# A change to a kernel

A Trainium2 kernel in Tile. Each change is traced through the code before it is run; then its result is given, and at the end why.

## The inputs

From the reference program:

~~~python
D_MODEL = 2048
BATCH = 1
SEQ = 512
DEPTH = 1
N_MIXERS = 4
PLE_DIM = 256
EPS = 1e-6
BLOCK = 128
SWA_HEADS = 32
SWA_KV_HEADS = 4
SWA_HEAD_DIM = 64
SWA_GROUP = SWA_HEADS // SWA_KV_HEADS
SWA_WIDTH = SWA_HEADS * SWA_HEAD_DIM
SWA_KV_WIDTH = SWA_KV_HEADS * SWA_HEAD_DIM
WINDOW = 128
REL_BUCKETS = 32
REL_MAX_DIST = 128
CONV_WIDTH = D_MODEL
CONV_TAPS = 3
SSM_WIDTH = D_MODEL
SSM_GROUP = 16
SSM_STATE = 64
SSM_GROUPS = SSM_WIDTH // SSM_GROUP
DT_MIN = 1e-3
DT_MAX = 1e-1
FOX_HEADS = 32
FOX_HEAD_DIM = 64
FOX_WIDTH = FOX_HEADS * FOX_HEAD_DIM
kernel_name = 'hybrid_swa_conv_s5_fox_trunk'
~~~

The reference program's inputs, by name, type and shape:

~~~text
x: float32 [1, 512, 2048]
p: float32 [1, 1, 512, 256]
norm_g: float32 [1, 2048]
final_g: float32 [2048]
rel_bias: float32 [32, 32]
swa_w_in: float32 [1, 2048, 4608]
swa_w_out: float32 [1, 2048, 2048]
swa_sinks: float32 [1, 32]
conv_w_in: float32 [0, 2048, 8192]
conv_kernel: float32 [0, 3, 2048]
conv_w_out: float32 [0, 2048, 2048]
ssm_w_in: float32 [0, 2048, 4096]
ssm_lam_re: float32 [0, 128, 64]
ssm_lam_im: float32 [0, 128, 64]
ssm_log_dt: float32 [0, 128]
ssm_b_re: float32 [0, 128, 64, 16]
ssm_b_im: float32 [0, 128, 64, 16]
ssm_c_re: float32 [0, 128, 16, 64]
ssm_c_im: float32 [0, 128, 16, 64]
ssm_d: float32 [0, 2048]
ssm_w_glu: float32 [0, 2048, 4096]
ssm_b_glu: float32 [0, 4096]
ssm_w_out: float32 [0, 2048, 2048]
fox_w_in: float32 [0, 2048, 8192]
fox_w_fg: float32 [0, 2048, 32]
fox_b_fg: float32 [0, 32]
fox_w_out: float32 [0, 2048, 2048]
ple_proj: float32 [1, 256, 2048]
ple_norm: float32 [1, 2048]
ple_gate: float32 [1, 2048, 2048]
~~~

## The kernel

This version passes the check below. Parts that the changes do not touch are left out, as marked.

~~~python
from contextlib import ExitStack
from functools import partial as partial_of
import numpy as np
import concourse.bass as bass
import concourse.tile as tile
from concourse import mybir
from concourse.masks import make_identity
from concourse._compat import with_exitstack
F32 = mybir.dt.float32
F32R = mybir.dt.float32r
AF = mybir.ActivationFunctionType
ALU = mybir.AluOpType
AX = mybir.AxisListType
PSUM = bass.MemoryType.PSUM
D = 2048
S = 512
P = 128
KC = D // P
NB = S // P
HEADS = 32
KVH = 4
HD = 64
PAIRS = HEADS // 2
GROUP = HEADS // KVH
HB = P // 2
QB = P // GROUP
STEP = 2 * QB
STEPS = S // STEP
BUCKETS = 32
MAX_DIST = 128
WINDOW = 128
PLE = 256
EPS = 1e-6
MASKED = -3.0e38
TOEP = 384
WARM = 34
PAD = 32
def bucket_of(dist):
    exact = BUCKETS // 2
    d = np.maximum(dist, 1).astype(np.float32)
    large = exact + (
        np.log(d / exact) / np.log(MAX_DIST / exact) * (BUCKETS - exact)
    ).astype(np.int32)
    large = np.minimum(large, BUCKETS - 1)
    return np.where(dist < exact, dist, large).astype(np.int32)
@with_exitstack
def trunk_kernel(ctx: ExitStack, tc: tile.TileContext, a: dict):
    nc = tc.nc
    def pool(name, bufs=1, **kw):
        return ctx.enter_context(tc.tile_pool(name=name, bufs=bufs, **kw))
    ctx.enter_context(tc.manual_schedule(engines={mybir.EngineType.PE, mybir.EngineType.SP}))
    const = pool("const")
    psum = pool("psum", bufs=2, space=PSUM)
    banks_s = ExitStack()
    others = {"s": banks_s.enter_context(tc.tile_pool(name="psum_s", bufs=2, space=PSUM))}
    const.tile([P, PAD], F32, name="pad")
    pn = const.tile([P, KC], F32, name="pn")
    whole = pool("whole", bufs=4)
    wpool = pool("wpool", bufs=3)
    acts = pool("acts", bufs=KC // 2)
    mid = ExitStack()
    more = mid.enter_context(tc.tile_pool(name="more", bufs=KC // 2))
    def quarter(name):
        return whole.tile([P, 4, S], F32, tag="quarter", name=name)
    def bank(name, tag):
        return others.get(tag, psum).tile([P, 512], F32, tag=tag, name=name)
    WE = 1024
    class Weights:
        def __init__(self):
            self.srcs, self.raw, self.made, self.open = [], [], [], []
        def add(self, src):
            self.srcs.append(src)
        def load(self, upto):
            for i in range(len(self.raw), upto):
                self.raw.append(wpool.tile([P, WE], F32, tag="wraw", name=f"wraw{i}"))
                nc.sync.dma_start(self.raw[i], self.srcs[i])
        def high(self):
            i = len(self.made)
            self.load(min(i + 3, len(self.srcs)))
            hi, lo = (wpool.tile([P, WE], F32R, tag=f"w{v}", name=f"w{v}{i}") for v in ("hi", "lo"))
            nc.scalar.copy(hi, self.raw[i])
            self.made.append(tuple(t.rearrange("p (k c) -> p k c", k=8) for t in (hi, lo)))
            self.open.append((lo, self.raw[i], hi))
        def low(self):
            lo, raw, hi = self.open.pop(0)
            nc.vector.tensor_sub(lo, raw, hi.bitcast(F32))
        def split(self):
            self.high()
            self.low()
    W = Weights()
    def mm3(ps, sh, sl, mh, ml, first, last, more=False):
        nc.tensor.matmul(ps, sh, mh, start=first, stop=False, skip_group_check=more)
        nc.tensor.matmul(ps, sh, ml, start=False, stop=False, skip_group_check=more)
        nc.tensor.matmul(ps, sl, mh, start=False, stop=last, skip_group_check=more)
    sinkb = const.tile([P, KVH], F32, name="sinkb")
    ident = const.tile([P, P], F32, name="ident")
    make_identity(nc, ident)
    kvq = mid.enter_context(tc.tile_pool(name="kvq", bufs=1))
    rb = kvq.tile([P, S], F32, name="rb")
    pre = ExitStack()
    start_pool = pre.enter_context(tc.tile_pool(name="start", bufs=3))
    w0s = {0: start_pool.tile([P, 768], F32, tag="w0", name="w0_0")}
    nc.scalar.dma_start(w0s[0][:, 512:], a["w_first"][0][:, 512:])
    warm = const.tile([P, 1], F32, name="warm")
    nc.vector.memset(warm, 1.0)
    nc.scalar.activation(warm, warm, AF.Sqrt)
    ones = nc.const_aps.tensor(1.0, [P, P], mybir.dt.bfloat16)
    warm_ps = bank("warm_ps", "p")
    for _ in range(WARM):
# ... lines 110 to 114 left out
    rstd1 = const.tile([P, NB], F32, name="rstd1")
    ssq1 = const.tile([P, NB], F32, name="ssq1")
    def run(gen):
        for _ in gen:
            pass
    def rsqrt_mean(out, ssq, n, nm):
        w = out.shape[-1]
        ms = const.tile([P, w], F32, name=f"ms_{nm}")
        rt = const.tile([P, w], F32, name=f"rt_{nm}")
        y = const.tile([P, w], F32, name=f"y_{nm}")
        t = const.tile([P, w], F32, name=f"t_{nm}")
# ... lines 126 to 140 left out
    for k in range(KC):
        both = start_pool.tile([P, 2, 768], F32R, tag="w0s", name=f"w0s{k}")
        wh, wl = both[:, 0], both[:, 1]
        xg = start_pool.tile([P, S + 1], F32, tag="xr", name=f"xr{k}")
        nc.sync.dma_start(xg, a["xT"][k * P : (k + 1) * P, :])
        xr, g1 = xg[:, :S], xg[:, S:]
        w0 = w0s[0] if k == 0 else start_pool.tile([P, 768], F32, tag="w0", name=f"w0_{k}")
# ... lines 148 to 151 left out
        h = room.tile([P, S], F32R, tag="ah", name=f"xh{k}")
        l = room.tile([P, S], F32R, tag="al", name=f"xl{k}")
# ... lines 154 to 202 left out
    def evac_q(c, ps):
        kv, u = divmod(c, 4)
        for n in range(2):
            if u == 0:
                raw_q[kv, n] = kvq.tile([P, 4, S // 2], F32, tag="rawq", name=f"rawq{kv}_{n}", bufs=3)
            here = slice(n * (S // 2), (n + 1) * (S // 2))
            nc.vector.tensor_mul(raw_q[kv, n][:, u], ps[:, here], rb[:, here])
    def make_q(n, e, lo):
        kv, b = divmod(n, NB)
        if (e, lo) == (0, False):
            Q[n] = kvq.tile([P, P // QB, GROUP, QB], F32R, tag="q", name=f"q{n}", bufs=2)
        q = Q[n]
        halves = slice(0, 64), slice(64, 128)
        src = raw_q[kv, b // 2][:, :, b % 2 * P : b % 2 * P + P].rearrange("p u (g q) -> p g u q", q=QB)
        at = q.rearrange("p g (u e) q -> p g u e q", e=2)
        if not lo:
            nc.scalar.copy(at[halves[e], :, :, e], src[halves[e]])
        else:
            nc.vector.tensor_sub(at[halves[1 - e], :, :, e], src[halves[e]], at[halves[e], :, :, e].bitcast(F32))
    for c in range(2):
        evac_q(c, q_ps[c])
    kt = [kvq.tile([P, S], F32, name=f"kt{t}") for t in range(2)]
    K = {}
    def scaled_key(t):
        nc.vector.scalar_tensor_tensor(
            out=kt[t], in0=kt_ps[t], scalar=HD ** -0.5, in1=rb, op0=ALU.mult, op1=ALU.mult
        )
    def make_key(h, lo):
        t, e = divmod(h, 2)
        if not lo:
            K[h] = kvq.tile([P, 2, S], F32R, tag="k", name=f"k{h}", bufs=2)
        k = K[h]
        same = slice(64 * e, 64 * e + 64)
        for o in (slice(0, 64), slice(64, 128)):
            if not lo:
                nc.scalar.copy(k[o, 0], kt[t][same])
            else:
                nc.vector.tensor_sub(k[o, 1], kt[t][same], k[same, 0].bitcast(F32))
    heads = lambda v: v.rearrange("p (h d) -> p h d", h=KVH)
    V = [kvq.tile([P, KVH, 2, HD], F32R, name=f"V{t}") for t in range(NB)]
    def split(dst, v):
        nc.scalar.copy(dst[:, :, 0, :], heads(v))
        nc.vector.tensor_sub(dst[:, :, 1, :], heads(v), dst[:, :, 0, :].bitcast(F32))
# ... lines 246 to 264 left out
    for b in range(exact, BUCKETS):
        d = np.nonzero(bk == b)[0]
        if len(d):
            lo, n = P - 1 + int(d.min()), len(d)
            nc.gpsimd.tensor_copy(tvec[:, lo : lo + n], relb[:, b : b + 1].to_broadcast([HEADS, n]))
    tdram = tc.dram_tile([HEADS, TOEP], F32, name="tdram")
    nc.gpsimd.dma_start(tdram, tvec)
    pre.close()
    banks_s.close()
    spsum = mid.enter_context(tc.tile_pool(name="psum_w", bufs=1, space=PSUM))
    apool = mid.enter_context(tc.tile_pool(name="attn", bufs=1, reuse_waits="tile"))
    U, T, PT, O, gates, biases = {}, {}, {}, {}, {}, {}
    DV = apool.tile([P, NB - 1, 2, KVH * 2 * HD], F32R, name="DV")
    diffs = {}
    def make_diff(n):
        if n == 1:
            diffs["all"] = quarter("diffs").rearrange("p k t -> p (k t)")
        w = KVH * HD
        v = values[0] if n == 3 else diffs["all"][:, 3 * S + (n - 1) * w : 3 * S + n * w]
        lower, upper = slice(0, HB), slice(HB, P)
        nc.gpsimd.tensor_sub(v[lower], values[n][lower], values[n - 1][lower])
        nc.gpsimd.tensor_sub(v[upper], values[n - 1][upper], values[n][upper])
        dst = diffs["all"][:, (n - 1) * S : n * S].bitcast(F32R)
        split(dst.rearrange("p (h l d) -> p h l d", h=KVH, l=2), v)
    def spread_diff(n):
        src = diffs["all"][:, (n - 1) * S : n * S]
        for b in range(2):
            for o in range(2):
                nc.sync.dma_start(DV[HB * o : HB * o + HB, n - 1, b].bitcast(F32), src[HB * b : HB * b + HB])
    def first_chores(i):
        if i == 0:
            for n in range(1, NB):
                make_diff(n)
        if 1 <= i < NB:
            split(V[i], values[i])
            spread_diff(i)
    def load_bias(kv):
        biases[kv] = apool.tile([P, P + HB], F32, tag="bias", name=f"bias{kv}", bufs=2)
        for h in range(GROUP):
            src = bass.AP(
                tensor=tdram.tensor, offset=tdram.offset + (GROUP * kv + h) * TOEP + HB, ap=[[1, QB], [1, P + HB]]
            )
            nc.sync.dma_start(biases[kv][QB * h : QB * h + QB], src)
    def where(i):
        kv, j = divmod(i, STEPS)
        g, half = divmod(j, 2)
        return kv, j, g, 2 * half
    def scores(i):
        kv, j, g, s = where(i)
        if j == 8 and kv + 1 < KVH:
            load_bias(kv + 1)
        key = K[kv]
        q = Q[i // 4]
        s_ps = SP[i] = spsum.tile([P, 2, S], F32, tag="w", name=f"s{i}")
        n = (HB, P)[g] if g < 2 else P + QB
        for u in range(2):
            st = q[:, (2 * i + u) % (P // QB)].rearrange("p h q -> p (h q)")
            first = 0 if g < 2 else (g - 2) * HB + (s + u) * QB
            nc.tensor.matmul(s_ps[:, u, : 2 * n], st, key[:, :, first : first + n], start=True, stop=True)
    SP = {}
    def place(i):
# ... lines 326 to 328 left out
        t = T[i] = apool.tile([P, 2, 4 + P + HB], F32, tag="t", name=f"t{i}", bufs=4)
# ... lines 330 to 340 left out
    def views(i):
        t, odd = T[i], where(i)[2] % 2
        return (t[:, :, 65:194], t[:, :, 65:193]) if odd else (t[:, :, 0:129], t[:, :, 1:129])
    def biased(i):
        kv, j, g, s = where(i)
        odd = g % 2
        n = (HB, P)[g] if g < 2 else P + QB
        t, s_ps, bias = T[i], SP.pop(i), biases[kv][:, ::-1]
        seen, pr = views(i)
        if g < 2:
# ... lines 351 to 365 left out
        sm = SM[i] = apool.tile([P, 8], F32, tag="sm", name=f"sm{i}", bufs=4)
        nc.vector.tensor_reduce(sm[:, 0:2], seen, axis=AX.X, op=ALU.max, negate=True)
    SM = {}
    def exps(i):
        seen, sm = views(i)[0], SM[i]
        for u in range(2):
            su = seen[:, u, :]
            nc.scalar.activation(su, su, AF.Exp, bias=sm[:, u : u + 1], accum_out=sm[:, 2 + u : 3 + u])
    def inverse(i):
        nc.vector.reciprocal(SM[i][:, 4:6], SM[i][:, 2:4])
    def shares(i):
        pr, sm = views(i)[1], SM.pop(i)
        for u in range(2):
            nc.scalar.mul(pr[:, u], pr[:, u], sm[:, 4 + u : 5 + u])
    def turn(i):
        pr = views(i)[1]
        T.pop(i)
        pt = PT[i] = bank(f"pt{i}", "t")[:, :256]
        for u in range(2):
            nc.tensor.transpose(pt[:, u * P : (u + 1) * P], pr[:, u, :], ident)
    def high(i):
        r = R[i] = apool.tile([P, 2, 256], F32R, tag="r", name=f"r{i}", bufs=2)
        nc.scalar.copy(r[:, 0], PT[i])
    R = {}
    def low(i):
# ... lines 391 to 394 left out
        if g >= 2:
            own = apool.tile([P, 256], F32R, tag="own", name=f"own{i}", bufs=2)
# ... lines 397 to 407 left out
    def weigh(i):
# ... lines 409 to 411 left out
        if j == 0:
            U[kv] = apool.tile([P, 4, S], F32, tag="u", name=f"u{kv}", bufs=2)
# ... lines 414 to 418 left out
        for low in range(2):
            nc.tensor.matmul(out, first, r[:, low], start=low == 0, stop=own is None and low == 1)
        if own is not None:
            nc.tensor.matmul(
                out, DV[:, n - 1, b, kv * 2 * HD : (kv + 1) * 2 * HD], own, start=False, stop=True
            )
    sides = [(slice(0, 64), slice(64, 128)), (slice(64, 128), slice(0, 64))]
    TMP = {}
    def cross(i):
        kv, j, g, s = where(i)
        if s:
            tmp = TMP[i] = apool.tile([P, 4, 4, QB], F32, tag="tmp", name=f"tmp{i}", bufs=1)
            for e, (o, x) in enumerate(sides):
                nc.scalar.copy(tmp[o], O[kv][x, :, :, e, :])
    def merge(i):
        kv, j, g, s = where(i)
        if s:
            tmp, ops = TMP.pop(i), O[kv]
            dst = U[kv][:, :, g * HB : (g + 1) * HB].rearrange("p u (g q) -> p g u q", q=QB)
            for e, (o, x) in enumerate(sides):
                nc.vector.tensor_add(dst[o], ops[o, :, :, e, :], tmp[o])
        if j == STEPS - 1:
            for c in range(4 * kv, 4 * kv + 4):
                weighed.add(c)
                if c in open_gates:
                    due.append(c)
    weighed, open_gates, due = set(), set(), []
    ah, al = {}, {}
    def gate_value():
        c = due.pop(0)
        src = gates[c // 4][:, c % 4, :]
        nc.vector.scalar_tensor_tensor(
            out=src, in0=src, scalar=0.5, in1=U[c // 4][:, c % 4], op0=ALU.mult, op1=ALU.mult
        )
    def evac_gate(c, ps):
        if c % 4 == 0:
            gates[c // 4] = quarter(f"gate{c // 4}")
        g = gates[c // 4][:, c % 4, :]
        nc.vector.tensor_mul(g, ps, rb)
        nc.scalar.activation(ps, g, AF.Tanh, scale=0.5)
        def rest():
            nc.vector.scalar_tensor_tensor(out=g, in0=ps, scalar=1.0, in1=g, op0=ALU.add, op1=ALU.mult)
            open_gates.add(c)
            if c in weighed:
                due.append(c)
        fill.append((None, rest))
    fill = []
    def blk(t):
        return slice(t * P, (t + 1) * P)
    rooms = []
    ORDER_OUT, ORDER_PLE = (1, 7, 2, 6, 5, 3, 4), (2, 7, 1, 6, 5, 3, 4)
    summed, copies, adds = {}, [], []
    def block(nm, r, c, jj, m):
        return a[nm][2 * (c - 1) + jj, 4 * (r - 1) + m]
    SUMS = [("w_out", 7), ("w_out", 5), ("w_out", 6), ("ple_gate", 7), ("ple_gate", 5)]
    small = {}
    def small_piece(kh, jj, i):
        return block("w_out", 2, 1, jj, 2 * kh + i)
    def small_sum(q, first, more):
        for i in range(2):
            t = small[q, i] = tc.dram_tile([P, WE], F32, name=f"small_{q}_{i}")
            copies.append((t, first(i)))
            adds.append((t, more(i)))
# ... lines 482 to 494 left out
    SUM_STEPS = 2 * len(copies) + 6
    def sum_weights(i):
        if i % 2 == 0 and i // 2 < len(copies):
            nc.sync.dma_start(*copies[i // 2])
        elif i % 2 == 1 and 0 <= i // 2 - 3 < len(adds):
            nc.gpsimd.dma_start(*adds[i // 2 - 3], accum_op=ALU.add, max_dma_last_dim=8192)
    class Pieces:
        def __init__(self):
            self.specs, self.base, self.made, self.grown, self.due = [], {}, {}, {}, []
            self.aside, self.first4, self.last4 = set(), 0, 0
        def add(self, kind, srcs, key=None):
            self.specs.append((kind, srcs, key))
        def _prepare(self, i):
            kind, src, key = self.specs[i]
            if kind == "grow":
                t = self.grown[key]
                nc.gpsimd.dma_start(t, src, accum_op=ALU.add)
            else:
                if kind == "seed":
                    t = self.grown[key] = rooms[0].tile([P, WE], F32, tag="grown", name=f"grown{i}", bufs=8)
                else:
                    t = wpool.tile([P, WE], F32, tag="wraw", name=f"braw{i}")
                nc.sync.dma_start(t.rearrange("p (k c) -> p k c", k=2) if kind == "proj" else t, src)
            self.base[i] = t
        def _split(self, i):
# ... lines 520 to 523 left out
            else:
                hi = wpool.tile([P, WE], F32R, tag="whi", name=f"bhi{i}")
                lo = wpool.tile([P, WE], F32R, tag="wlo", name=f"blo{i}")
# ... lines 527 to 531 left out
        def split_last(self, k, hi, lo):
            i = len(self.specs) - 8 + k
            raw = self.base.pop(i)
            nc.scalar.copy(hi, raw)
            nc.vector.tensor_sub(lo, raw, hi.bitcast(F32))
            self.made[i] = tuple([t[:, :512], t[:, 512:]] for t in (hi, lo))
        done = 0
        def ahead(self, i):
            last = len(self.specs) - 9
            for n in range(max(i, 0), min(i + 6, last) + 1):
                kind = self.specs[n][0]
                if n not in self.base and n >= self.done and kind not in ("grow", "part") and (kind == "seed" or n <= i + (4 if self.first4 <= i < self.last4 - 2 else 3)):
                    self._prepare(n)
            while self.done <= min(i + (3 if self.first4 <= i < self.last4 - 2 else 2), last):
                self._split(self.done)
                self.done += 1
        def get(self, i):
            self.ahead(i)
            kind, _, key = self.specs[i]
            if kind in ("seed", "grow"):
                n = next((n for n in range(i + 1, len(self.specs)) if self.specs[n][2] == key), None)
                if n is not None:
                    self.due.append((i + 6, partial_of(self._prepare, n)))
                elif key[0] == inside.nm:
                    self.due.append((i + GROW, partial_of(inside.grow, key)))
            while self.due and self.due[0][0] <= i:
                self.due.pop(0)[1]()
            return self.made.pop(i)
    B = Pieces()
    GROW = 4
    FOURTH = 14, 68
    FINAL_G = 6
    ORDER_IN = (1, 7, 6, 2, 5, 4, 3)
    class Inside:
        def __init__(self, nm):
            self.nm, self.made = nm, {}
        def grow(self, key):
            nm, jj, m = key
            nc.gpsimd.dma_start(B.grown[key], block(nm, 2, 1, jj, m), accum_op=ALU.add)
        def begin(self):
            s7 = rooms[0].tile([P, 2, 2, 512], F32, tag="partial", name="sum7", bufs=2)
            self.s7 = s7.rearrange("p i k c -> p i (k c)")
            self.t = {(kh, jj, i): B.grown[self.nm, jj, 2 * kh + i] for kh in range(2) for jj in range(2) for i in range(2)}
        def sums(self):
            for i in range(2):
                nc.gpsimd.dma_start(self.s7[:, i], self.t[1, 1, i])
                yield
            for i in range(2):
                self.grow_by(self.s7[:, i], self.t[0, 1, i])
                yield
            for i in range(2):
                self.grow_by(self.t[0, 1, i], self.t[0, 0, i])
                yield
        def grow_by(self, out, more):
            nc.gpsimd.dma_start(out, more, accum_op=ALU.add)
        def raw(self, q, i):
            if q == 7:
                return self.s7[:, i]
            return self.t[{1: (0, 0), 6: (0, 0), 5: (0, 1), 2: (1, 0), 4: (1, 0), 3: (1, 1)}[q] + (i,)]
        def split(self, q, i):
            if q == 1:
                self.grow_by(self.t[0, 0, i], self.s7[:, i])
            elif q == 2:
                self.grow_by(self.t[1, 0, i], self.t[0, 0, i])
        def forms(self):
            v = lambda r, c: gates[2 + c][:, :, 256 + r * P : 256 + (r + 1) * P]
            v11, v12, v21, v22 = v(0, 0), v(0, 1), v(1, 0), v(1, 1)
            for q in ORDER_IN:
# ... lines 600 to 605 left out
                fh = acts.tile([P, 4, P], F32R, tag="ah", name=f"ih{q}")
                fl = acts.tile([P, 4, P], F32R, tag="al", name=f"il{q}")
# ... lines 608 to 640 left out
    SHARED = [(3, 0, 0), (3, 0, 1), "n", (3, 0, 2), "n", "n", (3, 0, 3), "n", (3, 1, 0), "n", "n", (3, 1, 1), "n", "n", (3, 1, 2), (3, 1, 3)]
    SHARED += ["n"] * (14 - SHARED.count("n"))
    OUT = [(p, jj, m) for p in (1, 7) for jj in range(2) for m in range(4)]
# ... lines 644 to 650 left out
    OUT += SHARED
    def add_stage(nm, order):
        at = {}
        if nm == inside.nm:
            parts = [(q, i) for q in ORDER_IN for i in range(2)]
            smalls = [(q, i) for q in ORDER_IN for i in range(2)]
            for step in OUT:
                if step == "m":
                    q, i = smalls.pop(0)
                    raw = {1: (0, 0), 2: (1, 0), 3: (1, 1)}.get(q)
                    B.add("one", small_piece(*raw, i) if raw else small[q, i])
                    continue
                if step == "n":
                    B.add("part", inside, parts.pop(0))
                    continue
                p, jj, m = step
                if (nm, p) in SUMS:
                    src = summed[nm, p, jj, m]
# ... lines 669 to 672 left out
        def add_embeds(p, jj):
            if nm == "ple_gate" and p in (1, 5, 3, 4):
                j = jj + 2 * (p in (5, 3))
                B.add("proj", a["ple_proj"].rearrange("(k p) d -> p k d", p=P)[:, :, j * 512 : (j + 1) * 512])
        for p in order:
            for jj in range(2):
                if nm == "ple_gate" and (p, jj) == (4, 0):
                    for v in range(2):
                        at["e", v] = len(B.specs)
                        add_embeds(p, v)
                at[p, jj] = len(B.specs)
                for m in range(4):
                    if (nm, p) in SUMS:
# ... lines 686 to 696 left out
    class Forms:
        def __init__(self, quarters, nm):
            self.q, self.nm, self.made = quarters, nm, {}
        def steps(self, p):
            self.made[p] = []
            for h in range(2):
                a11, a21 = self.q[h][:, :, :256], self.q[h][:, :, 256:]
                a12, a22 = self.q[2 + h][:, :, :256], self.q[2 + h][:, :, 256:]
                if self.nm == "o":
                    src, sub = {
                        1: (a11, None), 7: (a11, (a21, a11)), 2: (a12, None), 6: (a11, (a22, a11)),
                        5: (a21, (a21, a22)), 3: (a12, (a12, a11)), 4: (a22, None),
                    }[p]
                else:
                    src, sub = {
                        2: (a12, None), 7: (a21, (a21, a11)), 1: (a11, None), 6: (a21, (a22, a21)),
                        5: (a11, (a11, a21)), 3: (a12, (a12, a21)), 4: (a22, None),
                    }[p]
                if sub:
                    nc.vector.tensor_sub(src, *sub)
                    yield
                for n in range(2):
                    v = src[:, 2 * n : 2 * n + 2]
                    fh = acts.tile([P, 2, 256], F32R, tag="ah", name=f"fh{self.nm}{p}_{h}{n}")
                    fl = acts.tile([P, 2, 256], F32R, tag="al", name=f"fl{self.nm}{p}_{h}{n}")
                    if p == 1:
                        nc.scalar.mul(fh, v, -1.0)
                        nc.vector.scalar_tensor_tensor(
                            out=fl, in0=v, scalar=-1.0, in1=fh.bitcast(F32), op0=ALU.mult, op1=ALU.subtract
                        )
                    else:
                        nc.scalar.copy(fh, v)
                        nc.vector.tensor_sub(fl, v, fh.bitcast(F32))
                    self.made[p].append((fh, fl))
                    yield
    out_forms = Forms(gates, "o")
    first_form = out_forms.steps(1)
    def projections():
        for m, (kind, c) in enumerate(kinds):
            ps = bank(f"{kind}ps{c}", "p")
            for k in range(KC):
                if m == len(kinds) - 1 and k % 8 == 0:
                    B.ahead(k // 8 - 2)
                if m == len(kinds) - 1 and k in (2, 5, 12, 14):
                    next(first_form, None)
                wh, wl = W.made[2 * m + k // 8]
                mm3(ps, wh[:, k % 8, :], wl[:, k % 8, :], xh[k], xl[k], k == 0, k == KC - 1)
                if k == KC - 1:
                    if kind == "q":
                        evac_q(c, ps)
                    else:
                        evac_gate(c, ps)
                yield
    proj = projections()
    during = ExitStack()
    during.enter_context(
        tc.manual_schedule(
            engines={getattr(mybir.EngineType, v) for v in ("PE", "SP", "Pool", "DVE", "Activation")}
        )
    )
    load_bias(0)
    blocks = KVH * STEPS
    at = 0
    def ksteps(n):
        nonlocal at
        for _ in range(n):
            while len(W.made) <= min(at // 8, len(W.srcs) - 1):
                W.split()
            at += 1
            next(proj)
    def splits(ahead):
        return len(W.made) <= min(at // 8 + ahead, len(W.srcs) - 1)
    for _ in range(2 * 2):
        while splits(2):
            W.split()
        ksteps(8)
    for e in range(2):
        for lo in (False, True):
            make_q(0, e, lo)
    while splits(2):
        W.split()
    ksteps(6)
    left = KC * len(kinds) - at
    def both(f, *v):
        fill.append((partial_of(f, *v, False), partial_of(f, *v, True)))
    for i in range(blocks + 3):
        if i % 4 in (0, 1) and 4 <= i + 4 - i % 4 < blocks:
            both(make_q, i // 4 + 1, i % 4)
            fill.insert(0, fill.pop())
        if i in (5, 20, 36):
            both(make_key, 1 + i // 16)
        if len(due) > sum(d is gate_value for _, d in fill):
            fill.append((None, gate_value))
        now = fill[:2]
        del fill[:2]
        while W.open:
            W.low()
        if 2 <= i < blocks + 2:
            turn(i - 2)
        if 3 <= i:
            weigh(i - 3)
        if i < blocks:
            scores(i)
            place(i)
        if 2 <= i < blocks + 2:
            high(i - 2)
        if 3 <= i:
            cross(i - 3)
        if 1 <= i < blocks + 1:
            shares(i - 1)
        for act, dve in now:
            if act:
                act()
        if i < blocks:
            biased(i)
        if 2 <= i < blocks + 2:
            low(i - 2)
        if 3 <= i:
            merge(i - 3)
        for act, dve in now:
            dve()
        if i < blocks:
            exps(i)
            first_chores(i)
        if splits(2):
            W.high()
        if i < blocks:
            inverse(i)
        todo = left // (blocks + 2 - i) if i < blocks + 2 else 0
        left -= todo
        ksteps(todo)
        if i < blocks:
            for n in range(i * SUM_STEPS // blocks, (i + 1) * SUM_STEPS // blocks):
                sum_weights(n)
    while W.open:
        W.low()
    for _ in proj:
        pass
    while fill:
        fill.pop(0)[1]()
    while due:
        gate_value()
    during.close()
    mid.close()
    others["s"] = pool("psum_s2", space=PSUM, bufs=2, reuse_waits="tile")
    late = pool("late", reuse_waits="tile")
    rooms.append(late)
    spare = late.tile([P, 2 * WE], F32R, name="spare")
    rooms.append(spare)
    B.first4, B.last4 = FOURTH
    x1 = [late.tile([P, NB, 512], F32, name=f"x1_{j}") for j in range(4)]
    fg = late.tile([P, D], F32, name="fg")
    pTh = late.tile([P, 2, S], F32R, name="pTh")
    pTl = late.tile([P, 2, S], F32R, name="pTl")
    ssq2 = const.tile([P, NB, 4], F32, name="ssq2")
    ssq3 = const.tile([P, NB, 5], F32, name="ssq3")
    chain = {}
    def banks(p, jj, nm):
        if p in (6, 5, 3):
            return chain[jj]
        tag = ("to" if p == 7 or (nm, p) == ("o", 2) else "sp")[jj]
        ps = [bank(f"{nm}{p}_{jj}_{tb}", tag) for tb in range(2)]
        if p == 1:
            chain[jj] = ps
        return ps
    later = []
    def some_later(parts):
        for _ in range(-(-len(later) // parts)):
            later.pop(0)()
    def unit(p, jj, at, forms, todo):
        ps = banks(p, jj, forms.nm)
        f = forms.made[p]
        first = p not in (6, 5, 3)
        for m in range(4):
            bh, bl = B.get(at[p, jj] + m)
            for kk in range(2):
                k = 2 * m + kk
                fh, fl = f[m]
                for tb in range(2):
                    mm3(ps[tb], fh[:, kk, blk(tb)], fl[:, kk, blk(tb)], bh[kk], bl[kk], first and k == 0, k == 7, not first)
            some_later(4 - m)
            todo()
        return ps
    def load_x(j):
        nc.sync.dma_start(x1[j][:, :2], a["x"].rearrange("(t p) d -> p t d", p=P)[:, :2, j * 512 : (j + 1) * 512])
    def add_x(j):
        nc.gpsimd.dma_start(
            x1[j][:, 2:], a["x"].rearrange("(t p) d -> p t d", p=P)[:, 2:, j * 512 : (j + 1) * 512], accum_op=ALU.add
        )
    def partial(nm):
        return late.tile([P, 2, 2, 512], F32, tag="partial", name=nm, bufs=2)
    def squares(t, j):
        junk = late.tile([P, 512], F32, tag="junk", name=f"junk{j}_{t}", bufs=3)
        nc.scalar.activation(junk, x1[j][:, t, :], AF.Square, accum_out=ssq2[:, t, j : j + 1])
    hT = {}
    VECTOR_TURNS = {(6, 0), (7, 0)}
    def turn(kp, th, tag):
        g = kp // 2
        if g not in hT:
            hT[g] = quarter(f"hT{g}")
        tp = bank(f"tp{kp}_{th}", tag)
        for n in range(2):
            k = 2 * kp + n
            for tb in range(2):
                src = x1[k // 4][:, 2 * th + tb, (k % 4) * P : (k % 4 + 1) * P]
                nc.tensor.transpose(tp[:, (2 * n + tb) * P : (2 * n + tb + 1) * P], src, ident)
        for n in range(2):
            k = 2 * kp + n
            out, src = hT[g][:, k % 4, th * 256 : th * 256 + 256], tp[:, n * 256 : n * 256 + 256]
            if (kp, th) in VECTOR_TURNS:
                nc.vector.tensor_scalar_mul(out, src, pn[:, k : k + 1])
            else:
                nc.scalar.mul(out, src, pn[:, k : k + 1])
    ple_forms = Forms(hT, "g")
    ple_first = ple_forms.steps(2)
    def add_y(p, jj, tb, ps):
        c11, c12, c21, c22 = ((2 * v + jj, 2 * u + tb) for u in range(2) for v in range(2))
        whither = {
            1: [(c11, -1)], 2: [(c11, 1)], 7: [(c22, 1), (c21, -1)], 6: [(c21, -1)], 5: [(c22, 1)], 3: [(c12, 1)],
            4: [(c21, 1)],
        }[p]
        for (j, t), sign in whither:
            xt = x1[j][:, t, :]
            if p == 7:
                nc.scalar.mul(xt, ps, float(sign))
            elif sign > 0:
                nc.vector.tensor_add(xt, ps, xt)
            else:
                nc.vector.tensor_sub(xt, xt, ps)
            if p in (5, 3):
                squares(t, j)
    turns = []
    def part(p, jj):
        ps = banks(p, jj, "o")
        f = out_forms.made[p]
        first = p not in (6, 5, 3)
        for m in range(4):
            fh, fl = f[m]
            bh, bl = B.get(at)
            for kk in range(2):
                k = 2 * m + kk
                for tb in range(2):
                    mm3(ps[tb], fh[:, kk, blk(tb)], fl[:, kk, blk(tb)], bh[kk], bl[kk], first and k == 0, k == 7, not first)
            if m == 3:
                posts = [partial_of(add_y, p, jj, tb, ps[tb]) for tb in range(2)]
                if p == 1:
                    held[p, jj] = posts
                else:
                    coming.extend(posts)
            yield
    def inner_part(p, forms, tags):
        x = None
        for q in ORDER_IN:
            if q in (1, 7, 2, 4):
                ps = bank(f"o{p}_{q}", tags[q])
                x = ps if q == 1 else x
            else:
                ps = x
            for i in range(2):
                bh, bl = B.get(at)
                fh, fl = forms[q]
                for kk in range(2):
                    k = 2 * i + kk
                    mm3(ps, fh[:, k], fl[:, k], bh[kk], bl[kk], q in (1, 7, 2, 4) and k == 0, k == 3, q in (6, 5, 3))
                if i == 1:
                    coming.append(partial_of(add_in, p, q, ps))
                yield
    def add_in(p, q, ps):
        whither = {
            1: [((0, 0), -1)], 2: [((0, 0), 1)], 7: [((1, 1), 1), ((1, 0), -1)], 6: [((1, 0), -1)],
            5: [((1, 1), 1)], 3: [((0, 1), 1)], 4: [((1, 0), 1)],
        }[q]
        for (r, c), sign in whither:
            j, t = c, (2 if p == 4 else 0) + r
            xt = x1[j][:, t, :]
            if sign > 0:
                nc.vector.tensor_add(xt, ps, xt)
            else:
                nc.vector.tensor_sub(xt, xt, ps)
            if q in (2, 5, 3, 4):
                squares(t, j)
    def turns_of(*v):
        for kp, th, tag in v:
            turn(kp, th, tag)
    x_at = {(1, 1, 2): 0, (7, 0, 2): 1, (6, 1, 1): 2, (6, 1, 3): 3}
    waiting = {(7, 0): (1, 0), (6, 0): (1, 1)}
    small_made = {}
    smalls = small_forms(small_made)
    seeds = [n for n, spec in enumerate(B.specs) if spec[0] == "seed" and spec[2][0] == inside.nm]
    sooner = {(p, jj, m): 4 * (p == 7) + 2 * jj + m // 2 for p in (1, 7) for jj in range(2) for m in (1, 3)}
    held, coming = {}, []
    inner_sums, inner_forms = inside.sums(), inside.forms()
    extra = {
        (5, 1, 0): [inside.begin, inner_sums, inner_sums], (5, 1, 1): [inner_forms, inner_sums, inner_sums],
        (5, 1, 2): [inner_forms, inner_sums, inner_sums], (5, 1, 3): [inner_forms], (3, 0, 0): [inner_forms],
        (3, 0, 1): [partial_of(turn, 0, 0, "o")],
        (3, 0, 3): [partial_of(turn, 1, 0, "o")],
        (3, 1, 0): [partial_of(turn, 2, 0, "o")],
        (3, 1, 1): [inner_forms, partial_of(turn, 3, 0, "o")], (3, 1, 2): [inner_forms], (3, 1, 3): [inner_forms],
        7: [partial_of(turn, 4, 0, "s")], 8: [partial_of(turn, 5, 0, "s"), ple_first],
        9: [partial_of(turn, 4, 1, "o"), ple_first], 10: [partial_of(turn, 6, 0, "p"), partial_of(turn, 7, 0, "p")],
        11: [partial_of(turn, 5, 1, "o"), ple_first],
        12: [partial_of(turn, 6, 1, "o"), ple_first], 13: [partial_of(turn, 7, 1, "o")],
    }
    extra[7, 0, 2] = extra[7, 1, 0] = [smalls]
    extra[6, 0, 0] = [partial_of(add_x, 0), partial_of(add_x, 1)]
    extra[6, 0, 1] = [partial_of(add_x, 2), partial_of(add_x, 3)]
    made, inner, seen = {}, inner_part(4, inside.made, {1: "t", 4: "t", 7: "o", 2: "o"}), 0
    inner2, seen2 = inner_part(2, small_made, {1: "t", 7: "t", 2: "o", 4: "o"}), 0
    ahead = {p: out_forms.steps(n) for p, n in zip((1, 7, 6, 5), (7, 6, 5, 3))}
    for at, step in enumerate(OUT):
        if step == "n":
            next(inner)
            step, p = seen, None
            seen += 1
        elif step == "m":
            next(inner2)
            step, p = ("m", seen2), None
            seen2 += 1
            if seen2 % 2 == 0:
                next(smalls, None)
        else:
            p, jj, m = step
            if m == 0:
                made[p, jj] = part(p, jj)
                later.extend(held.pop(waiting.get((p, jj)), ()))
            next(made[p, jj], None)
        for _ in range(-(-len(later) // 2)):
            later.pop(0)()
        later.extend(coming)
        coming.clear()
        if step in x_at:
            load_x(x_at[step])
        if step in sooner:
            B._prepare(seeds[sooner[step]])
        if p in ahead and (p != 5 or seen2 >= 10):
            next(ahead[p], None)
            if (jj, m) == (1, 3):
                run(ahead[p])
        for f in extra.get(step, ()):
            next(f, None) if hasattr(f, "send") else f()
        if step == FINAL_G:
            nc.sync.dma_start(fg, a["final_g"].partition_broadcast(P))
    turns = []
    run(ple_first)
    assert not turns
    rstd2 = const.tile([P, NB], F32, name="rstd2")
    ss2 = const.tile([P, NB], F32, name="ss2")
    pT = wpool.tile([P, WE], F32, tag="wraw", name="pT").rearrange("p (k t) -> p k t", k=2)
    nc.sync.dma_start(pT, a["pT"])
    nc.scalar.copy(pTh, pT)
    nc.vector.tensor_sub(pTl, pT, pTh.bitcast(F32))
    done = {t: 0 for t in range(NB)}
    def embed(t, w, tag, c=slice(0, 512)):
        e_ps = bank(f"e{t}_{done[t]}", tag)
        for k in range(2):
            mm3(e_ps[:, c], pTh[:, k, blk(t)], pTl[:, k, blk(t)], w[0][k][:, c], w[1][k][:, c], k == 0, k == 1)
        return e_ps
    def gated(t, j, zin, z, e_ps, c=slice(0, 512)):
        n = done[t]
        done[t] += 1
        xt = x1[j][:, t, c]
        nc.scalar.activation(z, zin, AF.Sigmoid, scale=rstd2[:, t : t + 1])
        yield
        nc.vector.tensor_mul(z, e_ps[:, c], z)
        nc.vector.tensor_add(xt, xt, z)
        yield
        if (t, j) != (3, 1):
            nc.scalar.activation(z, xt, AF.Square, accum_out=ssq3[:, t, n : n + 1])
        else:
            nc.vector.scalar_tensor_tensor(
                out=z, in0=xt, scalar=1.0, in1=xt, op0=ALU.mult, op1=ALU.mult, accum_out=ssq3[:, t, n : n + 1]
            )
    def gain(j):
        return fg[:, j * 512 : (j + 1) * 512]
    def by_gain(t, j):
        nc.vector.tensor_mul(x1[j][:, t, :], x1[j][:, t, :], gain(j))
    def store(t, j, queue=nc.sync):
        queue.dma_start(a["out"][t * P : (t + 1) * P, j * 512 : (j + 1) * 512], x1[j][:, t, :])
    def row(t, j, yn):
        xt = x1[j][:, t, :]
        nc.vector.scalar_tensor_tensor(out=xt, in0=xt, scalar=yn, in1=gain(j), op0=ALU.mult, op1=ALU.mult)
    def written():
        ctx.enter_context(
            tc.manual_schedule(
                engines={getattr(mybir.EngineType, v) for v in ("PE", "SP", "DVE", "Activation", "Pool")}
            )
        )
    s2, s7 = partial("s2"), partial("s7")
    turns = [(kp, 1) for kp in range(4)]
    def gate(p, jj, ps, e):
        zs = []
        for tb in range(2):
            v2, v7 = s2[:, jj, tb], s7[:, jj, tb]
            if p == 2:
                nc.scalar.copy(v2, ps[tb])
            elif p == 7:
                nc.scalar.copy(v7, ps[tb])
            elif p == 1:
                nc.vector.tensor_sub(v2, v2, ps[tb])
                zs.append((tb, jj, v2, v2))
            elif p == 6:
                nc.vector.tensor_add(v2, ps[tb], v7)
            elif p == 5:
                nc.vector.tensor_add(v7, ps[tb], v7)
                zs.append((2 + tb, 2 + jj, v7, v7))
            else:
                zs.append((tb, 2 + jj, ps[tb], late.tile([P, 512], F32, tag="junk", name=f"z{jj}_{tb}", bufs=3)))
        return [gated(*z, e[z[0]]) for z in zs]
    def gate_later(*v):
        zs = gate(*v)
        if zs:
            z, y = zs
            later[:0] = [lambda: (next(z), next(y)), lambda: next(z), lambda: next(y), lambda: (run(z), run(y))]
    rooms4 = {}
    early = {(6, 1, 2): 0, (5, 0, 2): 1, (5, 0, 3): 2, (5, 1, 2): 3, (5, 1, 3): 4, (3, 0, 3): 5, (3, 1, 2): 6}
    def split_last(k):
        if k == 0:
            B.split_last(k, spare[:, :WE], spare[:, WE:])
            return
        if k % 2:
            rooms4[(k - 1) // 2] = quarter(f"last{k}").rearrange("p k t -> p (k t)").bitcast(F32R)
        lo = late.tile([P, WE], F32R, tag="grown", name=f"low{k}", bufs=8)
        B.split_last(k, rooms4[(k - 1) // 2][:, (k - 1) % 2 * WE : ((k - 1) % 2 + 1) * WE], lo)
    for n, p in enumerate(ORDER_PLE[:-1]):
        nxt = ple_forms.steps(ORDER_PLE[n + 1])
        if n == 1:
            written()
        for jj in range(2):
            calls = iter(range(4))
            def todo():
                k = early.get((p, jj, next(calls)))
                if turns:
                    turn(*turns.pop(0), "t")
                    if not turns:
                        nc.vector.tensor_reduce(ss2, ssq2, axis=AX.X, op=ALU.add)
                        run(rsqrt_mean(rstd2, ss2, D, "r2"))
                    return
                next(nxt, None)
                if p == 2:
                    next(nxt, None)
                if k is not None:
                    split_last(k)
            ps = unit(p, jj, at_ple, ple_forms, todo)
            e = {}
            if p in (1, 5, 3):
                w = B.get(at_ple[p, jj] + 4)
                for t in (0, 1) if p in (1, 3) else (2, 3):
                    e[t] = embed(t, w, "to"[jj])
            if (p, jj) != (3, 1):
                later.insert(0, partial_of(gate_later, p, jj, ps, e))
        run(nxt)
    while later:
        later.pop(0)()
    w = [B.get(at_ple["e", jj]) for jj in range(2)]
    f = ple_forms.made[4]
    def block(jj, tb, tag, e_tag, c=slice(0, 512), less=None):
        ps = bank(f"last{jj}_{tb}_{c.start}", tag)
        for n, v in enumerate(less or ()):
            nc.tensor.matmul(ps[:, c], minus, v, start=n == 0, stop=False)
        for k in range(8):
            fh, fl = f[k // 2]
            bh, bl = B.made[at_ple[4, jj] + k // 2]
            mm3(ps[:, c], fh[:, k % 2, blk(tb)], fl[:, k % 2, blk(tb)], bh[k % 2][:, c], bl[k % 2][:, c], k == 0 and not less, k == 7)
        e_ps = embed(2 + tb, w[jj], e_tag, c)
        z = s2[:, jj, tb, c]
        def opened():
            if less:
                return gated(2 + tb, jj, ps[:, c], z, e_ps, c)
            nc.vector.tensor_sub(z, ps[:, c], z)
            return gated(2 + tb, jj, z, z, e_ps, c)
        return opened
    two = gate(3, 1, ps, e)
    for g in two:
        next(g)
    minus = late.tile([P, P], F32R, name="minus")
    less = [late.tile([P, 256], F32R, name=f"less{n}") for n in range(2)]
    nc.scalar.mul(minus, ident, -1.0)
    nc.scalar.copy(less[0], s2[:, 1, 1, 256:])
    nc.vector.tensor_sub(less[1], s2[:, 1, 1, 256:], less[0].bitcast(F32))
    for g in two:
        next(g)
    split_last(7)
    for g in two:
        run(g)
    yn2 = const.tile([P, 3], F32, name="yn2")
    ssum = const.tile([P, 3], F32, name="ssum")
    nc.vector.tensor_reduce(ssum[:, :2], ssq3[:, :2, :4], axis=AX.X, op=ALU.add)
    root = rsqrt_mean(yn2[:, :2], ssum[:, :2], D, "r3")
    next(root)
    g = block(0, 0, "s", "o")()
    run(root)
    next(g)
    for j in range(4):
        row(0, j, yn2[:, 0:1])
        store(0, j)
    next(g)
    run(g)
    for j in range(4):
        row(1, j, yn2[:, 1:2])
        store(1, j)
    g = block(1, 0, "s", "t")()
    next(g)
    for j in (2, 3):
        by_gain(2, j)
    next(g)
    run(g)
    for j in (2, 3):
        by_gain(3, j)
    nc.vector.tensor_reduce(ssum[:, 2:], ssq3[:, 2, :4], axis=AX.X, op=ALU.add)
    root = rsqrt_mean(yn2[:, 2:], ssum[:, 2:], D, "r4")
    next(root)
    g = block(0, 1, "p", "o")()
    run(root)
    next(g)
    for j in range(2):
        row(2, j, yn2[:, 2:])
        store(2, j)
    for j in (2, 3):
        nc.scalar.mul(x1[j][:, 2, :], x1[j][:, 2, :], yn2[:, 2:])
        store(2, j)
    next(g)
    run(g)
    base, ms, rt, im, ys, nw, yn = (const.tile([P, 1], F32, name=f"{v}_3") for v in ("base", "ms", "rt", "im", "ys", "nw", "yn"))
    g = block(1, 1, "p", "t", slice(0, 256))()
    next(g)
    by_gain(3, 0)
    next(g)
    run(g)
    n = done[3]
    nc.vector.tensor_reduce(base, ssq3[:, 3, :n], axis=AX.X, op=ALU.add)
    nc.vector.tensor_scalar(base, base, 1.0 / D, EPS, op0=ALU.mult, op1=ALU.add)
    nc.vector.tensor_mul(x1[1][:, 3, :256], x1[1][:, 3, :256], gain(1)[:, :256])
    last = block(1, 1, "s", "o", slice(256, 512), less)()
    n += 1
    next(last)
    next(last)
    run(last)
    lastsq = ssq3[:, 3, n - 1 : n]
    nc.scalar.activation(rt, lastsq, AF.Sqrt, scale=1.0 / D, bias=base)
    nc.vector.scalar_tensor_tensor(out=ms, in0=lastsq, scalar=1.0 / D, in1=base, op0=ALU.mult, op1=ALU.add)
    nc.vector.reciprocal(im, ms)
    nc.scalar.mul(ys, rt, im)
    nc.vector.scalar_tensor_tensor(out=nw, in0=rt, scalar=im, in1=rt, op0=ALU.mult, op1=ALU.mult)
    nc.vector.tensor_scalar(nw, nw, -0.5, 1.5, op0=ALU.mult, op1=ALU.add)
    nc.scalar.mul(yn, ys, nw)
    def scaled(out, x):
        nc.vector.tensor_scalar(out, x, ys, nw, op0=ALU.mult, op1=ALU.mult)
# ... lines 1245 to 1260 left out
    tiles = lambda v: f(v.reshape(KC, P, -1, P).transpose(2, 1, 0, 3).reshape(-1, P, KC * P))
# ... lines 1262 to 1285 left out
def kernel(**inputs):
# ... lines 1287 to 1290 left out
    for name, v in laid_out(inputs).items():
        arrays[f"in_{name}"] = v
        aps[name] = nc.dram_tensor(f"in_{name}", v.shape, mybir.dt.from_np(v.dtype), kind="ExternalInput").ap()
    aps["out"] = nc.dram_tensor("out_0", (S, D), F32, kind="ExternalOutput").ap()
    with tile.TileContext(nc) as tc, tc.manual_schedule(engines={mybir.EngineType.PE}):
        trunk_kernel(tc, aps)
    r = _run(nc, [arrays], core_ids=[0])
    return r.results[0]["out_0"].reshape(1, S, D)
~~~

## The check

Each version is built for the chip and then run in the instruction-level simulator with its race detector on. The run must end, and the outputs must be finite and agree with the reference within bounds. A version can fail by a data race, a semaphore race, a deadlock, NaN or inf, wrong values, a read of memory that it has not written, or a refusal by the build. The simulator fills memory that was never written with NaN and refuses most reads of bytes that still belong to an earlier tile. Tile gives a tile its slot at its first write; tiles of one tag take their slots in the order in which the code first writes them, while other ready work may be reordered; a deadlock over slots is found when the kernel is built.

## Change 1, to the kernel above

~~~diff
--- before.py
+++ after.py
@@ -925,7 +925,6 @@
                 nc.vector.tensor_sub(xt, xt, ps)
             if p in (5, 3):
                 squares(t, j)
-    turns = []
     def part(p, jj):
         ps = banks(p, jj, "o")
         f = out_forms.made[p]
@@ -990,9 +989,9 @@
         (5, 1, 0): [inside.begin, inner_sums, inner_sums], (5, 1, 1): [inner_forms, inner_sums, inner_sums],
         (5, 1, 2): [inner_forms, inner_sums, inner_sums], (5, 1, 3): [inner_forms], (3, 0, 0): [inner_forms],
         (3, 0, 1): [partial_of(turn, 0, 0, "o")],
-        (3, 0, 3): [partial_of(turn, 1, 0, "o")],
+        (3, 0, 3): [inner_forms, partial_of(turn, 1, 0, "o")], 4: [inner_forms], 6: [inner_forms],
         (3, 1, 0): [partial_of(turn, 2, 0, "o")],
-        (3, 1, 1): [inner_forms, partial_of(turn, 3, 0, "o")], (3, 1, 2): [inner_forms], (3, 1, 3): [inner_forms],
+        (3, 1, 1): [partial_of(turn, 3, 0, "o")],
         7: [partial_of(turn, 4, 0, "s")], 8: [partial_of(turn, 5, 0, "s"), ple_first],
         9: [partial_of(turn, 4, 1, "o"), ple_first], 10: [partial_of(turn, 6, 0, "p"), partial_of(turn, 7, 0, "p")],
         11: [partial_of(turn, 5, 1, "o"), ple_first],
@@ -1001,6 +1000,12 @@
     extra[7, 0, 2] = extra[7, 1, 0] = [smalls]
     extra[6, 0, 0] = [partial_of(add_x, 0), partial_of(add_x, 1)]
     extra[6, 0, 1] = [partial_of(add_x, 2), partial_of(add_x, 3)]
+    order = ExitStack()
+    order.enter_context(
+        tc.manual_schedule(
+            engines={getattr(mybir.EngineType, v) for v in ("PE", "SP", "Pool", "DVE", "Activation")}
+        )
+    )
     made, inner, seen = {}, inner_part(4, inside.made, {1: "t", 4: "t", 7: "o", 2: "o"}), 0
     inner2, seen2 = inner_part(2, small_made, {1: "t", 7: "t", 2: "o", 4: "o"}), 0
     ahead = {p: out_forms.steps(n) for p, n in zip((1, 7, 6, 5), (7, 6, 5, 3))}
@@ -1021,7 +1026,7 @@
                 made[p, jj] = part(p, jj)
                 later.extend(held.pop(waiting.get((p, jj)), ()))
             next(made[p, jj], None)
-        for _ in range(-(-len(later) // 2)):
+        for _ in range(len(later) if step in (8, 9) else -(-len(later) // 2)):
             later.pop(0)()
         later.extend(coming)
         coming.clear()
@@ -1037,9 +1042,8 @@
             next(f, None) if hasattr(f, "send") else f()
         if step == FINAL_G:
             nc.sync.dma_start(fg, a["final_g"].partition_broadcast(P))
-    turns = []
     run(ple_first)
-    assert not turns
+    order.close()
     rstd2 = const.tile([P, NB], F32, name="rstd2")
     ss2 = const.tile([P, NB], F32, name="ss2")
     pT = wpool.tile([P, WE], F32, tag="wraw", name="pT").rearrange("p (k t) -> p k t", k=2)
~~~

### Trace

1. Hunks, in the diff's order.
 - The first `turns = []` before `part` goes. It is a Python name only.
 - In `extra`, three of the seven `inner_forms` calls move from `(3,1,1)`, `(3,1,2)`, `(3,1,3)` to `(3,0,3)`, `4` and `6`. This touches tags `ah`/`al` in `acts` (8 slots each) and `gates[2]`, `gates[3]` (tag `quarter`, 4 slots).
 - `order` puts PE, SP, Pool, DVE and Activation in written order for the whole `OUT` loop.
 - At steps 8 and 9 all of `later` is popped instead of half. This touches PSUM banks `p`, `x1`, `ssq2` and `junk`.
 - The second `turns = []` and its assert go, and `order.close()` follows `run(ple_first)`.

2. Names. Is `turns` read before it is bound? In the printed code the reader is `todo` in the ple loop, and `turns = [(kp, 1) for kp in range(4)]` precedes it; `turns_of` uses only its argument. `order` also names a parameter of `add_stage`, which is local there. Both names are sound in the printed lines.

3. Keys. SHARED holds eight "n" plus six added, so n0..n13. `step, p = seen, None` gives n4 the integer 4 and n6 the integer 6, so the new keys are reached. The old `inner_forms` calls were (5,1,1), (5,1,2), (5,1,3), (3,0,0), (3,1,1), (3,1,2), (3,1,3), seven in all. The new ones are the first four plus (3,0,3), 4, 6, also seven. `forms` is partly left out; seven calls for the seven entries of `ORDER_IN` fit one form per call.

4. Is each form made before `inner_part` reads `forms[q]`? `ORDER_IN` is 1,7,6,2,5,4,3 with two n-steps each. q5 is read at n8 and made at (3,0,3); q4 is read at n10 and made at n4; q3 is read at n12 and made at n6. All are earlier than before, and the generator keeps its internal order. Could the earlier call disturb a source? `v` reads `gates[2+c][:, :, 256 + ...]`, the a22 half. Out-form 3 reads only a12 and a11, and out-form 5, which reads a22, is made during p=6. No conflict.

5. Fixed order makes slot waits the main danger: a first write must not need a release that is written later behind it. Count `ah` slots, taking one tile per inner form.
 - After (5,1,3): form 3 has 4 tiles, plus q1, q7, q6, so 7. At (3,0,0) q2 makes 8, which fits exactly.
 - At (3,0,3), q1 was last read at n1, already written. Live: 4 + q7, q6, q2 = 7; q5 makes 8.
 - At n4, n3 has finished q7 and (3,1,0) has finished form 3's first tile. Live: 3 + q6, q2, q5 = 6; q4 makes 7.
 - At n6, n5 ended q6 and (3,1,1) ended another form-3 tile. Live: 2 + q2, q5, q4 = 5; q3 makes 6.
 - At 8, 9, 11, 12 `ple_first` adds four tiles beside at most q5, q4, q3.
 The limit of 8 is met at every new call, by matmuls written earlier. `al` goes the same way.

6. Earlier in the loop, does ordered ACT overrun `acts`? During p=1 there are 4 + 4 tiles. `small_forms` is partly left out; if its tiles come from `acts`, then at (7,1,0) the count is form 7's last three, three of form 6 and two small ones, again 8. At (7,1,1) it is 2 + 4 + 2. From the printed lines no ninth live tile appears, but `OUT`'s lines 644 to 650 are unseen.

7. `quarter` slots: four gates fill all four. `hT[0]` is first written at (3,0,1) and `hT[1]` at (3,1,0). `gates[0]` and `gates[1]` are last read by form 3's `(a12, (a12, a11))`, which `run(ahead[p])` finishes by (5,1,3). `hT[2]` is written in `turn(4, 0, "s")` at step 7. It needs `gates[2]` or `gates[3]`, which inner forms read. With the old places (3,1,2) and (3,1,3), those reads would be written after step 7, and an ordered ACT would block on its own later copy. The last call now sits at step 6, before 7. `hT[3]` at step 10 takes the other one.

8. Simulate `later` in SHARED. (3,0,0) and (3,0,1) pop the two posts of (5,1), taking no older entry to remain. n1 adds I1, popped at n2. (3,0,3) adds Y0, Y1; n3 pops Y0 and adds I7; (3,1,0) pops Y1; n4 pops I7. n5 adds I6, popped at (3,1,1). n7 adds I2, popped at (3,1,2). (3,1,3) adds Z0, Z1. n8 now pops both, where half would leave Z1 for n9. n9 adds I5, n10 pops it; n11 adds I4, n12 pops it; n13 adds I3, left for the first `some_later`. So the flush only advances Z1 by one step.

9. Does that alter a value? Z1 is `add_y(3, 1, 1, ...)`, writing `x1[3][:, 1]` and `ssq2`. `turn(6, 0, "p")` and `turn(7, 0, "p")` at n10 read it, still after. n8's `q5` accumulates in the inner `t` bank, not in `p`. Values keep the same order. I3 writes `x1[1][:, 2]`, and `some_later(4 - m)` pops it before `todo` calls `turn(0, 1)`, as needed.

10. PSUM slots, two per tag, under ordered engines.
 - `s`: p=3 jj=0 holds both; Y0 and Y1 are written by (3,1,0), then `turn(4,0)` at 7 and `turn(5,0)` at 8.
 - `p`: Z0 and Z1 at n8, then two turns at n10.
 - `o`: turn(0,0) is evacuated in its own call; q7 opens at n2 and is read at n4; turn(1,0) and turn(2,0) share the other slot; q2 opens at n6, with q7 and turn(3,0) evacuated, and is read at (3,1,2). Turns at 9, 11, 12, 13 evacuate themselves.
 - `t`: the q1 bank stays to I3, and q4 takes the other at n10.
 No third bank is opened ahead of a needed evacuation. The Trainium skill's PSUM page warns that two engines in one bank and quadrant collide; here each reader and the next accumulation (I1 before q6 at n4, I6 before q5 at n8, I5 before q3 at n12) are written in dependence order in Tile, which generates those waits.

11. Weight tiles: `ahead(i)` splits through i+2, or i+3 inside `FOURTH`. Three of `whi`/`wlo` are live at i, with i-1 already read; the fourth case is in `_split`, partly left out. Raw slots: i+3 waits while i+2 is split, or i+4 while i+3 is split inside `FOURTH`, within 3. SP and PE were ordered already.

12. Pool: `sums` takes six calls, (5,1,0) to (5,1,2), before the parts need them. `add_x` at (6,0,0) follows the two posts of (7,1): `later` there is those two plus the two held ones of (1,1), and half of four pops exactly the first two. Accumulating DMAs to the same bytes keep their Tile waits. Eight seeds fit `grown` with `bufs=8`.

13. `ple_first` sources: at 8 it reads `hT[2][:, 0:2]` from `turn(4,0)`; at 9, kp 5 from step 8; at 11 and 12, kp 6 and 7 from step 10. All are written before. `order` opens after `during.close()` and closes before `written()`, so the nesting is simple. No new tile or size appears.

14. Weighing: no fault shown. The riskiest new access is the first write of `hT[2]` at step 7 under ordered ACT, closed by `6: [inner_forms]`; next is the exactly full `acts` at (3,0,3), closed by n1's reads. If something unseen breaks, slot deadlock at build is the likely form. The forecast is a pass.

Verdict before the run: it passes the check (chance of passing: 82 in 100).

### Result

The version passed the check.

## Why change 1 passed

A near version deadlocked:

~~~text
DeadlockException: Deadlock detected!
Tile hT2_6147 (needed by I-6153, InstActivation from kernel.py::909) is waiting for a slot of tag 'quarter' of pool 'whole' (bufs=4); all of that tag's slots are held by gate2_3998, gate3_4587, hT0_5948, hT1_6062.
Tile pT_6339 (needed by I-6340, InstDMACopy from kernel.py::1050) is waiting for a slot of tag 'wraw' of pool 'wpool' (bufs=3); all of that tag's slots are held by braw68_6246, braw69_6274, braw70_6317.
If the tiles on a line above must be live at the same time, raise bufs= for their tag or give some of them another tag.
  line 1299, in kernel: with tile.TileContext(nc) as tc, tc.manual_schedule(engines={mybir.EngineType.PE}):
~~~

From that version to this one:

~~~diff
--- before.py
+++ after.py
@@ -990,7 +990,7 @@
         (5, 1, 2): [inner_forms, inner_sums, inner_sums], (5, 1, 3): [inner_forms], (3, 0, 0): [inner_forms],
         (3, 0, 1): [partial_of(turn, 0, 0, "o")],
-        (3, 0, 3): [partial_of(turn, 1, 0, "o")],
+        (3, 0, 3): [inner_forms, partial_of(turn, 1, 0, "o")], 4: [inner_forms], 6: [inner_forms],
         (3, 1, 0): [partial_of(turn, 2, 0, "o")],
-        (3, 1, 1): [inner_forms, partial_of(turn, 3, 0, "o")], (3, 1, 2): [inner_forms], (3, 1, 3): [inner_forms],
+        (3, 1, 1): [partial_of(turn, 3, 0, "o")],
         7: [partial_of(turn, 4, 0, "s")], 8: [partial_of(turn, 5, 0, "s"), ple_first],
         9: [partial_of(turn, 4, 1, "o"), ple_first], 10: [partial_of(turn, 6, 0, "p"), partial_of(turn, 7, 0, "p")],
@@ -1027,5 +1027,5 @@
                 later.extend(held.pop(waiting.get((p, jj)), ()))
             next(made[p, jj], None)
-        for _ in range(-(-len(later) // 2)):
+        for _ in range(len(later) if step in (8, 9) else -(-len(later) // 2)):
             later.pop(0)()
         later.extend(coming)
~~~

The likeliest place to break was `turn(4, 0, "s")` at step 7. It makes the first write of `hT[2]`, on the Scalar queue, into a `quarter` tag with four slots. By then `hT[0]` and `hT[1]` hold two, and `gates[2]` and `gates[3]` stay held while inner forms still read them. `SHARED` puts n7 before `(3,1,2)` and `(3,1,3)`.

With `order` fixing the Activation queue, any inner-form read on that queue written after step 7 stands behind the blocked `nc.scalar.mul`; the lines of `forms` that issue those reads are left out. `(3, 0, 3): [inner_forms, ...], 4: [inner_forms], 6: [inner_forms]` puts all seven calls before step 7, so a gate slot is released first.

The near version kept the calls at `(3,1,2)` and `(3,1,3)`. Its message names `hT2_6147`, needed by InstActivation I-6153, with the slots held by gate2, gate3, hT0 and hT1. The `pT_6339` wait on `wraw` is likely downstream of that stall.

The passing starting kernel had the same late calls, but there only PE and SP were ordered at this point, so Activation work could be reordered. The deciding rule, that ordered work cannot pass a blocked first write, comes from the code's `manual_schedule` and the message. The `later` flush is not run separately; by the printed loop, half-pops would also empty Z1 at n9.

On a chip. No chip run of this version is shown, and a pass in the simulator leaves that open.

The trace in hindsight. Step 7 decided it: "an ordered ACT would block on its own later copy" is the near version's deadlock.

One detail in step 9 is false: "before `todo` calls `turn(0, 1)`, as needed". `turn(0, 1)` reads `x1[0]`, because `k // 4` is 0; I3 writes `x1[1][:, 2]`, which its own `squares` reads and `turn(2, 1)` is the first to transpose. The order still holds.

Recounted and sound: 8 + 6 n-steps, seven form calls, `acts` at 7, 8, 8, 7 and 6 tiles, given that no small form is still live. Steps 3, 5, 6, 7, 8, 11 and 12 lean on left-out `small_forms`, the left-out lines of `forms` and `_split`, and the missing part of `OUT`; the pass settles those doubts for the build and the simulator only.

To carry over. When a region's engines are newly held to written order, check for each tile's first write that the reads which free its slot are written earlier, above all those on the same queue.
